# A change to a kernel

A Trainium2 kernel in Tile for eight cores. Each change is traced through the code before it is run; then its result is given, and at the end why.

## The inputs

From the reference program:

~~~python
D_MODEL = 1024
BATCH = 1
SEQ = 512
DEPTH = 1
N_HEADS = 8
HEAD_DIM = 64
N_KV_HEADS = 2
GQA_REP = N_HEADS // N_KV_HEADS
D_ATTN = N_HEADS * HEAD_DIM
D_KV = N_KV_HEADS * HEAD_DIM
D_CONV = D_MODEL - D_ATTN
N_CONV_GROUPS = 8
CONV_K = 3
D_MIX = D_ATTN + D_CONV
CMP_BLOCK = 32
CMP_STRIDE = 16
CMP_HIDDEN = 2 * HEAD_DIM
SEL_BLOCK = 64
N_SEL = 16
WINDOW = 512
Q_BLOCK = 128
N_BUCKETS = 32
MAX_DISTANCE = 128
EPS = 1e-6
NEG = -1e30
FORCE_SCORE = 1e3
IN_SPLITS = (D_ATTN, 6 * D_KV, 3 * N_HEADS, D_ATTN, D_CONV, D_CONV, D_CONV, D_CONV)
IN_COLS = sum(IN_SPLITS)
kernel_name = "hymba_nsa_shortconv_hybrid"
_drawn_inputs = setup_float32
def setup_float32(seed: int = 0) -> dict:
    key = jax.random.key(0)
    ks = jax.random.split(key, 16)
    f32 = jnp.float32
    nrm = lambda k, shape, scale: jax.random.normal(k, shape, f32) * scale
    return {
        "x": nrm(ks[0], (BATCH, SEQ, D_MODEL), 1.0),
        "norm_w": 1.0 + nrm(ks[1], (DEPTH, D_MODEL), 0.01),
        "w_in": nrm(ks[2], (DEPTH, D_MODEL, IN_COLS), D_MODEL ** -0.5),
        "w_ck1": nrm(ks[3], (DEPTH, CMP_BLOCK, HEAD_DIM, CMP_HIDDEN), (CMP_BLOCK * HEAD_DIM) ** -0.5),
        "w_ck2": nrm(ks[4], (DEPTH, CMP_HIDDEN, HEAD_DIM), CMP_HIDDEN ** -0.5),
        "pe_k": nrm(ks[5], (DEPTH, CMP_BLOCK, HEAD_DIM), 0.02),
        "w_cv1": nrm(ks[6], (DEPTH, CMP_BLOCK, HEAD_DIM, CMP_HIDDEN), (CMP_BLOCK * HEAD_DIM) ** -0.5),
        "w_cv2": nrm(ks[7], (DEPTH, CMP_HIDDEN, HEAD_DIM), CMP_HIDDEN ** -0.5),
        "pe_v": nrm(ks[8], (DEPTH, CMP_BLOCK, HEAD_DIM), 0.02),
        "conv_w": nrm(ks[9], (DEPTH, CONV_K, D_CONV), CONV_K ** -0.5),
        "w_out": nrm(ks[10], (DEPTH, D_MIX, D_MODEL), D_MIX ** -0.5),
        "rel_bias": nrm(ks[11], (N_BUCKETS, N_HEADS), 0.5),
        "final_norm_w": 1.0 + nrm(ks[12], (D_MODEL,), 0.01),
    }
def setup_float32(seed=0):
    import zlib
    import numpy as np
    out = dict(_drawn_inputs(seed))
    spreads = {}
    factors = {'norm_w': 6.722,
     'w_ck1': 21.088,
     'w_ck2': 19.969,
     'pe_k': 64.0,
     'pe_v': 64.0,
     'final_norm_w': 33.346,
     'w_cv1': 6.286,
     'w_cv2': 4.923,
     'rel_bias': 8.0}
    for name, (base, spread) in spreads.items():
        noise = np.random.default_rng([zlib.crc32(name.encode()), seed]).standard_normal(out[name].shape)
        drawn = base * np.exp(spread * noise) if base else spread * noise
        out[name] = __import__('jax').numpy.asarray(drawn.astype(out[name].dtype))
    for name, factor in factors.items():
        out[name] = (out[name] * factor).astype(out[name].dtype)
    return out
def setup_inputs():
    return {k: jnp.asarray(v).astype(jnp.bfloat16) for k, v in setup_float32(0).items()}
~~~

## The kernel

This version passes the check below.

~~~python
import math
import ml_dtypes
import numpy as np
import concourse.bass as bass
from concourse import mybir
from concourse.masks import make_identity
from concourse.replica_groups import get_dma_mask_from_physical, logical_to_physical_core_id
BF = mybir.dt.bfloat16
F32 = mybir.dt.float32
AF = mybir.ActivationFunctionType
ALU = mybir.AluOpType
AX = mybir.AxisListType
GROUPS = [list(range(8))]
NEG = -1e30
EPS = 1e-6
def input_shard_spec():
    eight = ("core_a", "core_b", "hbm")
    four = ("core_b", "hbm")
    return {
        "w_ck1": (None, four, None, None),
        "w_cv1": (None, four, None, None),
        "pe_k": (None, four, None),
        "pe_v": (None, four, None),
        "conv_w": (None, None, eight),
        "rel_bias": (None, eight),
    }
def _bucket(n):
    n = np.maximum(n, 0)
    nf = np.maximum(n, 1).astype(np.float32)
    large = 16 + (np.log(nf / np.float32(16)) / np.float32(math.log(8.0)) * np.float32(16)).astype(np.int32)
    return np.where(n < 16, n, np.minimum(large, 31))
def _onehot():
    dist = np.arange(1024) - 512
    onehot = np.zeros((33, 1024), np.float32)
    b = _bucket(dist)
    for i, d in enumerate(dist):
        if d < 0:
            onehot[32, i] = NEG
        else:
            onehot[b[i], i] = 1.0
    return onehot
def _popcount(m):
    return bin(m).count("1")
class _InOrder:
    def __init__(self, tc, engine, dmas):
        self._tc, self._engine, self._last, self._head, self._dmas = tc, engine, None, None, dmas
    def partition_id(self):
        block = self._tc.nc.cur_bb.bb
        n = len(block.instructions)
        pid = self._engine.partition_id()
        for i in block.instructions[n:]:
            if self._last is not None:
                self._tc.add_manual_dep(i, self._last.ins.name,
                                        mybir.DependencyInfo(mybir.DependencyClass.NoSync, mybir.DependencyReason.DATA),
                                        reason="program order")
            self._head = i.name
        self._last = None
        return pid
    def __getattr__(self, name):
        call = getattr(self._engine, name)
        def issue(*args, **kwargs):
            inst = call(*args, **kwargs)
            before = [self._last.ins.name if self._last is not None else self._head]
            if name == "dma_start" and self._dmas:
                before.append(self._dmas[-1].ins.name)
            for b in before:
                if b is not None:
                    self._tc.add_manual_dep(inst.ins, b,
                                            mybir.DependencyInfo(mybir.DependencyClass.NoSync, mybir.DependencyReason.DATA),
                                            reason="program order")
            self._last = inst
            if name == "dma_start":
                self._dmas.append(inst)
            return inst
        return issue
def kernel(tc, ins, outs):
    nc = tc.nc
    bf = ml_dtypes.bfloat16
    quad_np = (np.arange(128)[:, None] % 32 == np.arange(128)[None, :] % 32).astype(np.float32)
    d_onehot = nc.inline_tensor(_onehot().astype(bf), name="onehot_c")
    d_quad = nc.inline_tensor(quad_np, name="quad_c")
    d_vec = nc.dram_tensor("vec_scratch", [1024], BF, kind="Internal")
    x = ins["x"][0]
    w_in = ins["w_in"][0].rearrange("(k p) c -> p k c", p=128)
    out = outs[0][0]
    dmas = []
    pe, ve, ac, sp = (_InOrder(tc, e, dmas) for e in (nc.tensor, nc.vector, nc.scalar, nc.sync))
    gp = nc.gpsimd
    gq = _InOrder(tc, nc.gpsimd, [])
    pid_a = nc.scalar.partition_id()
    pid_s = nc.sync.partition_id()
    def after(inst, other):
        tc.add_manual_dep(inst.ins, other.ins.name,
                          mybir.DependencyInfo(mybir.DependencyClass.Sync, mybir.DependencyReason.DATA), reason="load order")
    with tc.sbuf_pool(name="sb", bufs=1) as sb, tc.psum_pool(name="ps", bufs=1) as pp:
        def psum(dt=F32):
            return pp.tile([128, 512] if dt == F32 else [128, 1024], dt, tag="b", name="pb", bufs=6)
        def psum_long():
            return pp.tile([128, 512], F32, tag="l", name="pl", bufs=2)
        def S(shape, dt, name):
            return sb.tile(shape, dt, name=name)
        ident = S([128, 128], BF, "ident")
        flip = S([128, 128], BF, "flip")
        oneh = S([33, 1024], BF, "oneh")
        rbt = S([33, 1], BF, "rbt")
        one = S([128, 4], F32, "one")
        warm = S([128, 512], BF, "warm")
        land = [S([128, 8, 256], BF, f"land{h}") for h in range(2)]
        ve.memset(one[:], 1.0)
        epst = S([128, 1], F32, "epst")
        ve.memset(epst[:], EPS)
        ve.memset(warm[:], 0.0)
        pid_v = ve.partition_id()
        gp.memset(rbt[32:33, :], 1.0)
        make_identity(nc, ident[:])
        gp.memset(flip[:], 0.0)
        gp.affine_select(out=flip[:], in_=flip[:], compare_op=ALU.not_equal, fill=1.0, base=-127, pattern=[[1, 128]], channel_multiplier=1)
        for h in range(2):
            ve.memset(land[h][:], 0.0)
        xt = [S([128, 1024], BF, f"x{n}") for n in range(4)]
        nwr = S([8, 128], BF, "nwr")
        wA = S([128, 8, 128], BF, "wA")
        wB = S([128, 8, 128], BF, "wB")
        wC = S([128, 8, 4, 64], BF, "wC")
        wZ = S([128, 8, 88], BF, "wZ")
        grp_a, grp_s = pid_a // 4, pid_s // 4
        def load_x(n):
            sp.dma_start(out=xt[n][:], in_=x[n * 128:(n + 1) * 128, :])
        def load_wc(s):
            dst = wC[:, :, s, :] if s < 4 else wZ[:, :, 0:64]
            return sp.dma_start(out=dst, in_=w_in[:, :, bass.ds(pid_s * 64 + (1816 + 512 * s if s < 4 else 1304), 64)])
        load_x(0)
        sp.dma_start(out=nwr[:], in_=ins["norm_w"][0].rearrange("(k p) -> k p", p=128))
        load_x(1)
        ac.dma_start(out=wB[:, :, 64:128], in_=w_in[:, :, bass.ds((pid_a % 4) * 128 + grp_a * 64 + 768, 64)])
        sp.dma_start(out=oneh[:], in_=d_onehot[:])
        sp.dma_start(out=rbt[0:32, :], in_=ins["rel_bias"][:])
        ac.dma_start(out=wB[:, :, 0:64], in_=w_in[:, :, bass.ds(grp_a * 64 + 640, 64)])
        load_x(2)
        load_x(3)
        ac.activation(one[:, 1:2], one[:, 0:1], AF.Sqrt)
        sp.dma_start(out=wA[:, :, 0:64], in_=w_in[:, :, bass.ds(pid_s * 64, 64)])
        sp.dma_start(out=wA[:, :, 64:128], in_=w_in[:, :, bass.ds(grp_s * 64 + 512, 64)])
        w1 = S([128, 8, 128], BF, "w1")
        per = S([8, 2, 64], BF, "per")
        w2 = S([128, 2, 64], BF, "w2")
        cwr = S([3, 64], BF, "cwr")
        def keep_warm(n):
            pw = psum()
            for _ in range(n):
                pe.matmul(pw[:], lhsT=warm[:, 0:128], rhs=warm[:], start=True, stop=True)
        keep_warm(6)
        nw = S([128, 8], F32, "nw")
        wAh = S([128, 8, 128], BF, "wAh")
        wAl = S([128, 8, 128], BF, "wAl")
        wBh = S([128, 8, 128], BF, "wBh")
        xT = S([128, 8, 512], BF, "xT")
        ss = S([128, 4], F32, "ss")
        junk = S([128, 1024], BF, "junk")
        p2 = psum_long()
        p1 = psum_long()
        def nw_bc(k0, k1, w):
            return nw[:, k0:k1].unsqueeze(2).to_broadcast([128, k1 - k0, w])
        def transposes(n):
            px = psum(BF)
            for k in range(8):
                pe.transpose(px[:, k * 128:(k + 1) * 128], xt[n][:, k * 128:(k + 1) * 128], ident[:])
            ve.tensor_copy(xT[:, :, n * 128:(n + 1) * 128], px[:].rearrange("p (k t) -> p k t", k=8))
            ac.activation(junk[:], xt[n][:], AF.Square, accum_out=ss[:, n:n + 1])
        def t2(n):
            for k in range(8):
                pe.matmul(p2[:, n * 128:(n + 1) * 128], lhsT=wBh[:, k, :], rhs=xT[:, k, n * 128:(n + 1) * 128], start=(k == 0), stop=(k == 7))
        transposes(0)
        pn = psum(BF)
        pe.transpose(pn[:, 0:8], nwr[:], ident[0:8, 0:8])
        ve.tensor_copy(nw[:], pn[:, 0:8])
        transposes(1)
        pv = psum()
        for c in range(8):
            pe.matmul(pv[:, c:c + 1], lhsT=oneh[:, c * 128:(c + 1) * 128], rhs=rbt[:], start=True, stop=True)
        keep_warm(2)
        vec = S([128, 8], BF, "vec")
        ve.tensor_copy(vec[:], pv[:, 0:8])
        ve.tensor_tensor(wBh[:, :, 64:128], wB[:, :, 64:128], nw_bc(0, 8, 64), op=ALU.mult)
        gp.tensor_tensor(wBh[:, :, 0:64], wB[:, :, 0:64], nw_bc(0, 8, 64), op=ALU.mult)
        sp.dma_start(out=d_vec[:].rearrange("(c p) -> p c", p=128), in_=vec[:])
        DT = S([128, 512], BF, "DT")
        qlb = S([95, 512], BF, "qlb")
        kb = S([95, 31], BF, "kb")
        sp.dma_start(out=w1[64:128, :, :], in_=ins["w_ck1"][0].rearrange("j d h -> d j h"))
        sp.dma_start(out=w1[0:64, :, :], in_=ins["w_cv1"][0].rearrange("j d h -> d j h"))
        sp.dma_start(out=per[:, 0, :], in_=ins["pe_v"][0])
        sp.dma_start(out=per[:, 1, :], in_=ins["pe_k"][0])
        sp.dma_start(out=cwr[:], in_=ins["conv_w"][0])
        sp.dma_start(out=DT[:], in_=bass.AP(tensor=d_vec, offset=385, ap=[[1, 128], [1, 512]]))
        load_wc(4)
        sp.dma_start(out=wZ[:, :, 64:88], in_=w_in[:, :, 1280:1304])
        sp.dma_start(out=qlb[64:95, :], in_=bass.AP(tensor=d_vec, offset=1, ap=[[16, 31], [1, 512]]))
        transposes(2)
        t2(0)
        transposes(3)
        t2(1)
        t2(2)
        t2(3)
        ms = S([128, 4], F32, "ms")
        sd = S([128, 4], F32, "sd")
        rstd = S([128, 4], F32, "rstd")
        rh = S([128, 2, 4], BF, "rh")
        ve.tensor_scalar(ms[:], ss[:], 1.0 / 1024, EPS, op0=ALU.mult, op1=ALU.add)
        ac.activation(sd[:], ms[:], AF.Sqrt)
        ve.tensor_tensor(wAh[:, 0:4, :], wA[:, 0:4, :], nw_bc(0, 4, 128), op=ALU.mult)
        ve.reciprocal(rstd[:], sd[:])
        ve.tensor_copy(rh[:, 0, :], rstd[:])
        ve.tensor_tensor(rh[:, 1, :], rstd[:], rh[:, 0, :], op=ALU.subtract)
        wAf = S([128, 8, 128], F32, "wAf")
        for c in (slice(0, 4), slice(4, 8)):
            gp.tensor_tensor(wAf[:, c, :], wA[:, c, :], nw_bc(c.start, c.stop, 128), op=ALU.mult)
        kvs = S([128, 512], BF, "kvs")
        kT = S([128, 512], BF, "kT")
        vT = S([128, 512], BF, "vT")
        kv_copy = ac.activation(kvs[64:128, :], p2[64:128, :], AF.Copy)
        for k in range(4, 8):
            ac.activation(wAh[:, k, :], wA[:, k, :], AF.Copy, scale=nw[:, k:k + 1])
        with tc.collective(replica_groups=GROUPS, shared_outs=[kT[:], vT[:]], sems=1, stream="kv") as cc:
            for arm in tc.SwitchCoreId([mybir.EngineType.Pool]):
                r = arm.logical % 8
                base = arm.logical - r
                g4 = base + (r // 4) * 4
                q4 = r % 4
                inc = 0
                dst = (kT if q4 % 2 == 0 else vT)[(q4 // 2) * 64:(q4 // 2) * 64 + 64, :]
                for o in range(4):
                    tgt = logical_to_physical_core_id(g4 + o, arm.node_id_4)
                    mask = get_dma_mask_from_physical(arm.pa.phys, tgt)
                    inc += _popcount(get_dma_mask_from_physical(tgt, arm.pa.phys))
                    cc.remote_dma(dst, kvs[64:128, :], remote_sem=cc.sems[0], pid=tgt % 8, routing_id=arm.pa.rid, dma_engine_mask=mask)
                cc.wait_inc(cc.sems[0], inc, acquire=[kT[:], vT[:]])
        after(load_wc(3), kv_copy)
        load_wc(0)
        load_wc(2)
        load_wc(1)
        sp.dma_start(out=w2[:, 0, :], in_=ins["w_ck2"][0])
        sp.dma_start(out=w2[:, 1, :], in_=ins["w_cv2"][0])
        for c in (slice(0, 4), slice(4, 8)):
            gp.tensor_tensor(wAl[:, c, :], wAf[:, c, :], wAh[:, c, :], op=ALU.subtract)
        for k in range(4):
            pe.matmul(p1[:], lhsT=wAh[:, k, :], rhs=xT[:, k, :], start=(k == 0), stop=False)
        pr = psum()
        for n in range(4):
            for v in range(2):
                pe.matmul(pr[:, n * 128:(n + 1) * 128], lhsT=rh[:, v, n:n + 1].to_broadcast([128, 128]), rhs=ident[:],
                          start=(v == 0), stop=(v == 1))
        for k in range(4, 8):
            pe.matmul(p1[:], lhsT=wAh[:, k, :], rhs=xT[:, k, :], start=False, stop=False)
        rbc = S([128, 512], F32, "rbc")
        ac.activation(rbc[:], pr[:], AF.Copy)
        ac.activation(one[:, 2:3], sd[:, 0:1], AF.Tanh)
        pbb = psum()
        for dl in range(4):
            pe.matmul(pbb[:, (3 - dl) * 128:(4 - dl) * 128], lhsT=DT[:, dl * 128:(dl + 1) * 128], rhs=flip[:], start=True, stop=True)
        BB = S([128, 512], F32, "BB")
        ac.activation(BB[:], pbb[:], AF.Copy)
        ppe = psum(BF)
        pe.transpose(ppe[:, 0:8], per[:].rearrange("j s d -> j (s d)"), ident[0:8, 0:8])
        pcw = psum(BF)
        for hf in range(2):
            pe.transpose(pcw[hf * 64:hf * 64 + 64, 0:3], cwr[:], ident[0:3, 0:3])
        segv = S([64, 8, 32], BF, "segv")
        segk = S([128, 2, 8, 32], BF, "segk")
        gp.memset(segk[64:128, 1], 0.0)
        gp.tensor_copy(kb[64:95, :], flip[0:31, 97:128])
        half = (pid_v % 4) // 2
        odd = (pid_v % 2) * 8
        def windows(t):
            return t[:].rearrange("p (a b) -> p a b", b=16)[:, bass.ds(half, 31), bass.ds(odd, 8)]
        xn = S([128, 8, 512], BF, "xn")
        for k in range(8):
            ve.tensor_scalar(xn[:, k, :], xT[:, k, :], nw[:, k:k + 1], None, op0=ALU.mult)
        rv, p1v, p2v = windows(rbc), windows(p1), windows(p2)
        sg = S([128, 8, 31], F32, "sg")
        qf = S([64, 512], F32, "qf")
        qh = S([128, 512], BF, "qh")
        def q_half(h):
            c = slice(h * 256, h * 256 + 256)
            ve.scalar_tensor_tensor(qh[0:64, c], p1[0:64, c], 0.125, rbc[0:64, c], op0=ALU.mult, op1=ALU.mult)
            ac.activation(qh[64:128, c], qh[0:64, c], AF.Copy)
        ve.tensor_tensor(segv[:, :, 0:31].rearrange("p j c -> p c j"), p2v[0:64], rv[0:64], op=ALU.mult)
        ve.tensor_copy(segk[64:128, 0, :, 31], ppe[64:128, 0:8])
        ve.tensor_copy(segv[:, :, 31], ppe[0:64, 0:8])
        cw = S([128, 3], F32, "cw")
        ve.tensor_scalar(cw[:], pcw[:, 0:3], 0.5, None, op0=ALU.mult)
        dg = S([128, 3, 128], BF, "dg")
        rst = S([128, 256], F32, "rst")
        rst2 = S([128, 256], F32, "rst2")
        ve.tensor_copy(rst[0:64, :], rbc[0:64, 0:256])
        ve.tensor_copy(rst[64:128, :], rbc[64:128, 256:512])
        for j in range(3):
            ve.tensor_scalar(dg[:, j, :], ident[:], cw[:, j:j + 1], None, op0=ALU.mult)
        ks = S([128, 512], BF, "ks")
        vs = S([128, 512], BF, "vs")
        for hf in range(2):
            c = slice(hf * 256, hf * 256 + 256)
            ve.tensor_tensor(ks[:, c], kT[:, c], rbc[:, c], op=ALU.mult)
        for hf in range(2):
            c = slice(hf * 256, hf * 256 + 256)
            gp.tensor_tensor(vs[:, c], vT[:, c], rbc[:, c], op=ALU.mult)
        gp.tensor_tensor(rst2[:], rst[:], rst[:], op=ALU.mult)
        for k in range(8):
            pe.matmul(p1[:], lhsT=wAl[:, k, :], rhs=xT[:, k, :], start=False, stop=(k == 7))
        pq = [None] * 5
        def conv_mm(s, k0=0, k1=8):
            if k0 == 0:
                pq[s] = psum()
            for k in range(k0, k1):
                for hf in range(2):
                    pe.matmul(pq[s][hf * 64:hf * 64 + 64, 0:256], lhsT=wC[:, k, s, :] if s < 4 else wZ[:, k, 0:64], rhs=xn[:, k, hf * 256:(hf + 1) * 256],
                              start=(k == 0), stop=(k == 7))
        mn = S([128, 8], F32, "mn")
        va = S([128, 4, 2, 64], BF, "va")
        den = S([128, 4, 3], F32, "den")
        rc = S([128, 4, 3], F32, "rc")
        cf = S([128, 4, 3], F32, "cf")
        tg = S([128, 4, 3], F32, "tg")
        po = [None, None]
        att = [dict() for _ in range(8)]
        def qk(a):
            i, s = a // 2, a % 2
            nk = (i + 1) * 128
            sl = slice(s * 64, s * 64 + 64)
            att[a]["S"] = psum()
            pe.matmul(att[a]["S"][:, 0:nk], lhsT=qh[sl, i * 128:(i + 1) * 128], rhs=ks[sl, 0:nk], start=True, stop=True)
        def soft_max(a):
            nk = (a // 2 + 1) * 128
            att[a]["N"] = S([128, nk], F32, f"ng{a}")
            ve.tensor_tensor_reduce(att[a]["N"][:], att[a]["S"][:, 0:nk], BB[:, 512 - nk:512], -1.0, 3e38, ALU.add, ALU.min, mn[:, a:a + 1])
        def soft_exp(a):
            i, s = a // 2, a % 2
            att[a]["P"] = S([128, (i + 1) * 128], BF, f"P{a}")
            ac.activation(att[a]["P"][:], att[a]["N"][:], AF.Exp, bias=mn[:, a:a + 1], scale=-1.0, accum_out=den[:, i, s + 1:s + 2])
        def soft(a):
            soft_max(a)
            soft_exp(a)
        def w_rc(i):
            ve.reciprocal(rc[:, i, 1:3], den[:, i, 1:3])
        def w_cf(i):
            ve.scalar_tensor_tensor(cf[:, i, 1:3], tg[:, i, 1:3], 1.0, rc[:, i, 1:3], op0=ALU.add, op1=ALU.mult)
        def w_rows(a):
            i, s = a // 2, a % 2
            att[a]["W"] = S([128, (i + 1) * 128], BF, f"W{a}")
            ve.tensor_scalar(att[a]["W"][:], att[a]["P"][:], cf[:, i, s + 1:s + 2], None, op0=ALU.mult)
        def ptr(a):
            att[a]["T"] = psum(BF)
            for j in range(a // 2 + 1):
                pe.transpose(att[a]["T"][:, j * 128:(j + 1) * 128], att[a]["W"][:, j * 128:(j + 1) * 128], ident[:])
        def evac(a):
            nk = (a // 2 + 1) * 128
            att[a]["PT"] = S([128, nk], BF, f"PT{a}")
            if a == 6:
                ve.tensor_copy(att[a]["PT"][:], att[a]["T"][:, 0:nk])
            else:
                ac.activation(att[a]["PT"][:], att[a]["T"][:, 0:nk], AF.Copy)
        def pvm(a):
            i, s = a // 2, a % 2
            h = i // 2
            if a % 4 == 0:
                po[h] = psum_long()
            for j in range(i + 1):
                pe.matmul(po[h][h * 64:h * 64 + 64, (i % 2) * 128:(i % 2) * 128 + 128], lhsT=va[:, j, s, :], rhs=att[a]["PT"][:, j * 128:(j + 1) * 128],
                          start=(a % 4 == 0 and j == 0), stop=False, tile_position=(0, h * 64))
        u = S([128, 258], BF, "u")
        vc = S([128, 64], BF, "vc")
        pcT = S([128, 512], BF, "pcT")
        gq.memset(vc[:], 0.0)
        gq.memset(pcT[:], 0.0)
        gp.memset(u[0:64, 0:2], 0.0)
        hp = S([128, 62], F32, "hp")
        hall = S([128, 4, 62], F32, "hall")
        zs = S([128, 256], F32, "zs")
        g3 = S([128, 4, 3, 1], F32, "g3")
        tz = S([128, 256], F32, "tz")
        zz = S([128, 256], F32, "zz")
        p1s = S([64, 512], F32, "p1s")
        ve.tensor_tensor(sg[64:128].rearrange("p j c -> p c j"), p1v[64:128], rv[64:128], op=ALU.mult)
        q_half(0)
        ac.activation(p1s[:], p1[0:64, :], AF.Copy, scale=0.125)
        gq.tensor_tensor(qf[:, 0:256], p1s[:, 0:256], rbc[0:64, 0:256], op=ALU.mult)
        ve.tensor_copy(segk[64:128, 0, :, 0:31], sg[64:128])
        pg = psum()
        for n in range(4):
            for k in range(8):
                pe.matmul(pg[:, n * 24:(n + 1) * 24], lhsT=xn[:, k, n * 128:(n + 1) * 128], rhs=wZ[:, k, 64:88], start=(k == 0), stop=(k == 7))
        ve.tensor_tensor(segk[64:128, 1, :, 0:31], sg[64:128], segk[64:128, 0, :, 0:31], op=ALU.subtract)
        ve.tensor_tensor(g3[:], pg[:, 0:96].rearrange("p (n b h) -> p n b h", n=4, h=8)[:, :, :, bass.ds(pid_v, 1)],
                         rstd[:].unsqueeze(2).unsqueeze(3).to_broadcast([128, 4, 3, 1]), op=ALU.mult)
        ac.activation(tg[:], g3[:].rearrange("p n b o -> p n (b o)"), AF.Tanh, scale=0.5)
        qk(0)
        qk(1)
        soft(0)
        phv = psum()
        for j in range(8):
            pe.matmul(phv[:, 0:32], lhsT=w1[0:64, j, :], rhs=segv[:, j, :], start=(j == 0), stop=(j == 7))
        ve.tensor_scalar(hp[:, 31:62], phv[:, 0:31], phv[:, 31:32], None, op0=ALU.add)
        ph = psum()
        for v in range(2):
            for j in range(8):
                pe.matmul(ph[:, 0:32], lhsT=w1[64:128, j, :], rhs=segk[64:128, v, j, :], start=(v == 0 and j == 0), stop=(v == 1 and j == 7))
        qk(2)
        hp_last = ve.tensor_scalar(hp[:, 0:31], ph[:, 0:31], ph[:, 31:32], None, op0=ALU.add)
        soft(1)
        conv_mm(4)
        with tc.collective(replica_groups=GROUPS, shared_outs=[hall[:]], sems=1, stream="hid") as cc:
            for arm in tc.SwitchCoreId([mybir.EngineType.Pool]):
                r = arm.logical % 8
                base = arm.logical - r
                g4 = base + (r // 4) * 4
                inc = 0
                for o in range(4):
                    tgt = logical_to_physical_core_id(g4 + o, arm.node_id_4)
                    mask = get_dma_mask_from_physical(arm.pa.phys, tgt)
                    inc += _popcount(get_dma_mask_from_physical(tgt, arm.pa.phys))
                    cc.remote_dma(hall[:, r % 4, :], hp[:], remote_sem=cc.sems[0], pid=tgt % 8, routing_id=arm.pa.rid, dma_engine_mask=mask)
                cc.wait_inc(cc.sems[0], inc, acquire=[hall[:]])
        wo = S([128, 8, 1024], BF, "wo")
        wo_src = ins["w_out"][0].rearrange("(b r p) c -> b p r c", b=2, p=64)
        for q in range(4):
            for hf in range(2):
                d = sp.dma_start(out=wo[hf * 64:hf * 64 + 64, 2 * q:2 * q + 2, :], in_=wo_src[hf][:, 2 * q:2 * q + 2, :])
                if q == 0 and hf == 0:
                    after(d, hp_last)
        quad = S([128, 128], F32, "quad")
        sp.dma_start(out=quad[:], in_=d_quad[:])
        fwb = S([128, 256], BF, "fwb")
        xres = S([128, 2, 256], BF, "xres")
        for g in range(4):
            sp.dma_start(out=fwb[g * 32:g * 32 + 32, :],
                         in_=ins["final_norm_w"][g * 256:(g + 1) * 256].unsqueeze(0).to_broadcast([32, 256]))
        for g in range(4):
            sp.dma_start(out=xres[g * 32:g * 32 + 32, :, :],
                         in_=x.rearrange("(h r) c -> r h c", h=2)[bass.ds(pid_s * 32, 32), :, g * 256:(g + 1) * 256])
        def conv_evac(s, name):
            t = S([128, 256], F32, name)
            ac.activation(t[:], pq[s][:, 0:256], AF.Copy)
            return t
        q_half(1)
        qk(3)
        soft(2)
        after(gq.tensor_tensor(qf[:, 256:512], p1s[:, 256:512], rbc[0:64, 256:512], op=ALU.mult), hp_last)
        gq.tensor_tensor(qlb[0:64, :], qf[:], qh[0:64, :], op=ALU.subtract)
        qk(4)
        zr = conv_evac(4, "zr")
        gq.tensor_tensor(zs[:], zr[:], rst[:], op=ALU.mult)
        pvt = psum(BF)
        for n in range(4):
            pe.transpose(pvt[:, n * 128:(n + 1) * 128], vs[:, n * 128:(n + 1) * 128], ident[:])
        soft(3)
        conv_mm(3)
        w_rc(0)
        w_cf(0)
        w_rows(0)
        cz = S([128, 256], F32, "cz")
        m1 = S([128, 256], F32, "m1")
        tcz = S([128, 256], F32, "tcz")
        conv_mm(0)
        hs = S([128, 2, 31], F32, "hs")
        ht = S([128, 2, 31], F32, "ht")
        h2 = S([128, 2, 31], F32, "h2")
        hh = S([128, 2, 31], BF, "hh")
        hl = S([128, 2, 31], BF, "hl")
        ve.reduce_sum(hs[:].rearrange("p s c -> p (s c)"), hall[:].rearrange("p s c -> p c s"), axis=AX.X)
        ac.activation(va[:], pvt[:, 0:512].rearrange("p (n s d) -> p n s d", n=4, s=2), AF.Copy)
        ac.activation(ht[:], hs[:], AF.Tanh, scale=0.5)
        soft_max(4)
        w_rows(1)
        ve.scalar_tensor_tensor(h2[:], ht[:], 1.0, hs[:], op0=ALU.add, op1=ALU.mult)
        w_rc(1)
        ve.tensor_copy(hh[:], h2[:])
        w_cf(1)
        ve.tensor_tensor(hl[:], h2[:], hh[:], op=ALU.subtract)
        w_rows(2)
        w_rows(3)
        czr = conv_evac(3, "czr")
        gq.tensor_tensor(cz[:], czr[:], rst[:], op=ALU.mult)
        gq.tensor_tensor(m1[:], czr[:], rst2[:], op=ALU.mult)
        soft_exp(4)
        pk = psum()
        for v, src in enumerate((hh, hl)):
            pe.matmul(pk[0:64, 0:31], lhsT=w2[:, 0, :], rhs=src[:, 0, :], start=(v == 0), stop=(v == 1))
        for v, src in enumerate((hh, hl)):
            pe.matmul(pk[0:31, 64:128], lhsT=src[:, 1, :], rhs=w2[:, 1, :], start=(v == 0), stop=(v == 1))
        qk(5)
        qk(6)
        ptr(0)
        ptr(1)
        khl = S([128, 31], BF, "khl")
        ve.tensor_scalar(kb[0:64, :], pk[0:64, 0:31], 0.5, None, op0=ALU.mult)
        ac.activation(vc[0:31, :], pk[0:31, 64:128], AF.Copy, scale=0.5)
        ve.scalar_tensor_tensor(khl[64:128, :], pk[0:64, 0:31], 0.5, kb[0:64, :], op0=ALU.mult, op1=ALU.subtract)
        ve.tensor_copy(khl[0:64, :], kb[0:64, :])
        ac.activation(tz[:], zs[:], AF.Tanh, scale=0.5)
        gq.tensor_tensor(zz[:], tz[:], zs[:], op=ALU.mult)
        gq.tensor_tensor(zz[:], zz[:], zs[:], op=ALU.add)
        soft(5)
        evac(0)
        evac(1)
        hS = conv_evac(0, "hS")
        hS2 = S([128, 256], F32, "hS2")
        gq.tensor_tensor(hS2[:], hS[:], rst2[:], op=ALU.mult)
        wz = S([128, 256], F32, "wz")
        wzb = S([128, 256], F32, "wzb")
        pc = psum()
        for i in range(4):
            isl = slice(i * 128, (i + 1) * 128)
            o = pc[:, i * 32:i * 32 + 31]
            pe.matmul(o, lhsT=qlb[:, isl], rhs=kb[:], start=True, stop=False)
            pe.matmul(o, lhsT=qh[:, isl], rhs=khl[:], start=False, stop=True)
        soft(6)
        ptr(2)
        ptr(3)
        qk(7)
        conv_mm(2)
        conv_mm(1)
        pcv = pc[:, 0:128].rearrange("p (n c) -> p n c", n=4)[:, :, 0:31]
        mc = S([128, 4], F32, "mc")
        sc = S([128, 4, 31], F32, "sc")
        pcx = S([128, 4, 31], F32, "pcx")
        pcw_ = S([128, 4, 31], BF, "pcw_")
        ve.tensor_reduce(mc[:], pcv, axis=AX.X, op=ALU.max)
        w_rc(2)
        ve.tensor_scalar(mc[:], mc[:], -1e25, None, op0=ALU.max)
        w_cf(2)
        ve.tensor_tensor(sc[:], pcv, mc[:].unsqueeze(2).to_broadcast([128, 4, 31]), op=ALU.subtract)
        ac.activation(pcx[:], sc[:], AF.Exp)
        evac(2)
        ac.activation(tcz[:], cz[:], AF.Tanh, scale=0.5)
        soft(7)
        evac(3)
        ve.reduce_sum(den[:, :, 0], pcx[:], axis=AX.X)
        w_rows(4)
        ve.tensor_scalar(den[:, :, 0], den[:, :, 0], 1e-30, None, op0=ALU.max)
        w_rows(5)
        ve.reciprocal(rc[:, :, 0], den[:, :, 0])
        ve.tensor_tensor(u[:, 2:258], pq[2][:, 0:256], hS2[:], op=ALU.mult)
        ve.scalar_tensor_tensor(cf[:, :, 0], tg[:, :, 0], 1.0, rc[:, :, 0], op0=ALU.add, op1=ALU.mult)
        ve.tensor_copy(u[64:128, 0:2], u[0:64, 256:258])
        ve.tensor_tensor(pcw_[:], pcx[:], cf[:, :, 0:1].to_broadcast([128, 4, 31]), op=ALU.mult)
        pvm(0)
        pvm(1)
        pvm(2)
        pvm(3)
        py = psum()
        for j in range(3):
            pe.matmul(py[:, 0:256], lhsT=dg[:, j, :], rhs=u[:, j:j + 256], start=(j == 0), stop=(j == 2))
        pct = psum(BF)
        for i in range(4):
            pe.transpose(pct[0:31, i * 128:(i + 1) * 128], pcw_[:, i, :], ident[:])
        ac.activation(pcT[0:31, :], pct[0:31, 0:512], AF.Copy)
        ve.scalar_tensor_tensor(wz[:], tcz[:], 1.0, m1[:], op0=ALU.add, op1=ALU.mult)
        w_rc(3)
        ve.tensor_tensor(wzb[:], pq[1][:, 0:256], wz[:], op=ALU.mult)
        w_cf(3)
        def pvc(i):
            h = i // 2
            pe.matmul(po[h][h * 64:h * 64 + 64, (i % 2) * 128:(i % 2) * 128 + 128], lhsT=vc[:], rhs=pcT[:, i * 128:(i + 1) * 128],
                      start=False, stop=(i % 2 == 1), tile_position=(0, h * 64))
        w_rows(6)
        w_rows(7)
        ptr(4)
        ptr(5)
        pvc(0)
        pvc(1)
        ptr(6)
        ptr(7)
        evac(4)
        evac(5)
        evac(7)
        res = [S([128, 256], BF, f"res{h}") for h in range(2)]
        fs, fd, fr = ([S([128, 1], F32, f"{n}{h}") for h in range(2)] for n in ("fs", "fd", "fr"))
        pf = [None, None]
        def open_project(h):
            pf[h] = psum()
            pe.matmul(pf[h][:, 0:256], lhsT=ident[:], rhs=xres[:, h, :], start=True, stop=False)
        def project(h, r0=0, r1=8):
            for r in range(r0, r1):
                for g in range(4):
                    pe.matmul(pf[h][g * 32:g * 32 + 32, 0:256], lhsT=mall[h][:, r, :], rhs=wo[:, r, g * 256:(g + 1) * 256], start=False, stop=(r == 7),
                              tile_position=(0, g * 32))
        def row_sum(h):
            sq = S([128, 256], F32, f"sq{h}")
            ac.activation(sq[:], pf[h][:, 0:256], AF.Square, accum_out=fs[h][:])
            pq2 = psum()
            pe.matmul(pq2[:, 0:1], lhsT=quad[:], rhs=fs[h][:], start=True, stop=True)
            ac.activation(fd[h][:], pq2[:, 0:1], AF.Sqrt, scale=1.0 / 1024, bias=epst[:, 0:1])
        def norm_out(h):
            ve.reciprocal(fr[h][:], fd[h][:])
            ve.scalar_tensor_tensor(res[h][:], pf[h][:, 0:256], fr[h][:], fwb[:], op0=ALU.mult, op1=ALU.mult)
        mix = [S([128, 256], BF, f"mix{h}") for h in range(2)]
        mall = [S([128, 8, 32], BF, f"mall{h}") for h in range(2)]
        def attn_half(h):
            hsl = slice(h * 64, h * 64 + 64)
            ve.scalar_tensor_tensor(mix[h][0:64, :], po[h][hsl, 0:256], 0.25, zz[hsl, :], op0=ALU.mult, op1=ALU.mult)
        def conv_half(h):
            hsl = slice(h * 64, h * 64 + 64)
            ve.tensor_tensor(mix[h][64:128, :], py[hsl, 0:256], wzb[hsl, :], op=ALU.mult)
        def exchange(h):
            with tc.collective(replica_groups=GROUPS, shared_outs=[mall[h][:]], sems=1, stream=f"a2a{h}") as cc:
                inc = cc.remote_dma_broadcast_einops(mall[h][:], mix[h][:].rearrange("p (s f) -> p s f", s=8), remote_sem=cc.sems[0], rearrange="R p S f -> S p R f")
                cc.wait_inc(cc.sems[0], inc, acquire=[mall[h][:]])
        conv_half(0)
        attn_half(0)
        exchange(0)
        evac(6)
        open_project(0)
        pvm(4)
        pvm(5)
        pvm(6)
        pvm(7)
        pvc(2)
        pvc(3)
        conv_half(1)
        attn_half(1)
        exchange(1)
        open_project(1)
        def gather():
            with tc.collective(replica_groups=GROUPS, shared_outs=[land[0][:], land[1][:]], sems=4, stream="out") as cc:
                for arm in tc.SwitchCoreId([mybir.EngineType.Pool]):
                    r = arm.logical % 8
                    base = arm.logical - r
                    p0 = logical_to_physical_core_id(base, arm.node_id_4)
                    mask = get_dma_mask_from_physical(arm.pa.phys, p0)
                    inc = sum(_popcount(get_dma_mask_from_physical(logical_to_physical_core_id(base + o, arm.node_id_4), p0)) for o in range(8))
                    pieces = [(h, c) for h in range(2) for c in range(2)]
                    for h, c in pieces:
                        cc.remote_dma(land[h][c * 64:c * 64 + 64, r, :], res[h][c * 64:c * 64 + 64, :], remote_sem=cc.sems[2 * h + c], pid=p0 % 8, routing_id=arm.pa.rid, dma_engine_mask=mask)
                    if r == 0:
                        for h, c in pieces:
                            cc.wait_inc(cc.sems[2 * h + c], inc, acquire=[land[h][c * 64:c * 64 + 64, :, :]])
        def store(h):
            for g in range(4):
                eng = sp if g % 2 == 0 else ac
                eng.dma_start(out=out[h * 256:(h + 1) * 256, g * 256:(g + 1) * 256].rearrange("(r p) f -> p r f", p=32), in_=land[h][g * 32:g * 32 + 32, :, :])
        ac.activation(one[:, 3:4], one[:, 0:1], AF.Sqrt)
        project(0)
        project(1, 0, 5)
        row_sum(0)
        project(1, 5, 8)
        norm_out(0)
        row_sum(1)
        norm_out(1)
        gather()
        store(0)
        store(1)
~~~

## The check

Each version is built for the chip and then run in the instruction-level simulator with its race detector on. The run must end, and the outputs must be finite and agree with the reference within bounds. A version can fail by a data race, a semaphore race, a deadlock, NaN or inf, wrong values, a read of memory that it has not written, or a refusal by the build. The simulator fills memory that was never written with NaN and refuses most reads of bytes that still belong to an earlier tile. Tile gives a tile its slot at its first write; tiles of one tag take their slots in the order in which the code first writes them, while other ready work may be reordered; a deadlock over slots is found when the kernel is built. The race detector takes semaphore waits and drains, with what follows from them, as order. Queue order serves between TensorE's matmuls and transposes, except in the row-tile case below; on another engine it does not order a compute instruction's write after an earlier compute instruction's read, whatever the distance. It also counts as data races, when nothing orders them, two engines on one PSUM bank and 32-partition quadrant, reads included; two matmuls from different row tiles of one tiling mode into one bank and quadrant; and two Pool instructions in which different Q7 cores both read or both write the same 16 partitions, the cores being counted from each operand's start partition. A wait on an engine's compute instruction covers its earlier compute instructions. Most reads of SBUF or PSUM bytes last written under another tensor's name are refused, padding included.

## Change 1, to the kernel above

~~~diff
--- before.py
+++ after.py
@@ -327,12 +327,16 @@
             i, s = a // 2, a % 2
             nk = (i + 1) * 128
             sl = slice(s * 64, s * 64 + 64)
-            att[a]["S"] = psum()
-            pe.matmul(att[a]["S"][:, 0:nk], lhsT=qh[sl, i * 128:(i + 1) * 128], rhs=ks[sl, 0:nk], start=True, stop=True)
+            if i < 2 and s == 1:
+                att[a]["S"] = att[a - 1]["S2"]
+            else:
+                t = psum()
+                att[a]["S"], att[a]["S2"] = t[:, 0:nk], t[:, 256:256 + min(nk, 256)]
+            pe.matmul(att[a]["S"], lhsT=qh[sl, i * 128:(i + 1) * 128], rhs=ks[sl, 0:nk], start=True, stop=True)
         def soft_max(a):
             nk = (a // 2 + 1) * 128
             att[a]["N"] = S([128, nk], F32, f"ng{a}")
-            ve.tensor_tensor_reduce(att[a]["N"][:], att[a]["S"][:, 0:nk], BB[:, 512 - nk:512], -1.0, 3e38, ALU.add, ALU.min, mn[:, a:a + 1])
+            ve.tensor_tensor_reduce(att[a]["N"][:], att[a]["S"], BB[:, 512 - nk:512], -1.0, 3e38, ALU.add, ALU.min, mn[:, a:a + 1])
         def soft_exp(a):
             i, s = a // 2, a % 2
             att[a]["P"] = S([128, (i + 1) * 128], BF, f"P{a}")
@@ -348,17 +352,30 @@
             i, s = a // 2, a % 2
             att[a]["W"] = S([128, (i + 1) * 128], BF, f"W{a}")
             ve.tensor_scalar(att[a]["W"][:], att[a]["P"][:], cf[:, i, s + 1:s + 2], None, op0=ALU.mult)
-        def ptr(a):
+        def ptr(i):
+            nk = (i + 1) * 128
+            T = psum(BF)
+            for s in range(2):
+                for j in range(i + 1):
+                    pe.transpose(T[:, s * nk + j * 128:s * nk + (j + 1) * 128], att[2 * i + s]["W"][:, j * 128:(j + 1) * 128], ident[:])
+            att[2 * i]["T"] = T
+        def ptr_one(a):
             att[a]["T"] = psum(BF)
             for j in range(a // 2 + 1):
                 pe.transpose(att[a]["T"][:, j * 128:(j + 1) * 128], att[a]["W"][:, j * 128:(j + 1) * 128], ident[:])
-        def evac(a):
+        def evac(i):
+            nk = (i + 1) * 128
+            t = S([128, 2 * nk], BF, f"PT{i}")
+            ac.activation(t[:], att[2 * i]["T"][:, 0:2 * nk], AF.Copy)
+            att[2 * i]["PT"], att[2 * i + 1]["PT"] = t[:, 0:nk], t[:, nk:2 * nk]
+        def evac_one(a):
             nk = (a // 2 + 1) * 128
-            att[a]["PT"] = S([128, nk], BF, f"PT{a}")
-            if a == 6:
-                ve.tensor_copy(att[a]["PT"][:], att[a]["T"][:, 0:nk])
+            t = S([128, nk], BF, f"PTa{a}")
+            if a % 2 == 0:
+                ve.tensor_copy(t[:], att[a]["T"][:, 0:nk])
             else:
-                ac.activation(att[a]["PT"][:], att[a]["T"][:, 0:nk], AF.Copy)
+                ac.activation(t[:], att[a]["T"][:, 0:nk], AF.Copy)
+            att[a]["PT"] = t[:]
         def pvm(a):
             i, s = a // 2, a % 2
             h = i // 2
@@ -482,6 +499,12 @@
         gq.tensor_tensor(cz[:], czr[:], rst[:], op=ALU.mult)
         gq.tensor_tensor(m1[:], czr[:], rst2[:], op=ALU.mult)
         soft_exp(4)
+        hS = conv_evac(0, "hS")
+        hS2 = S([128, 256], F32, "hS2")
+        gq.tensor_tensor(hS2[:], hS[:], rst2[:], op=ALU.mult)
+        ac.activation(tz[:], zs[:], AF.Tanh, scale=0.5)
+        gq.tensor_tensor(zz[:], tz[:], zs[:], op=ALU.mult)
+        gq.tensor_tensor(zz[:], zz[:], zs[:], op=ALU.add)
         pk = psum()
         for v, src in enumerate((hh, hl)):
             pe.matmul(pk[0:64, 0:31], lhsT=w2[:, 0, :], rhs=src[:, 0, :], start=(v == 0), stop=(v == 1))
@@ -490,23 +513,16 @@
         qk(5)
         qk(6)
         ptr(0)
-        ptr(1)
         khl = S([128, 31], BF, "khl")
         ve.tensor_scalar(kb[0:64, :], pk[0:64, 0:31], 0.5, None, op0=ALU.mult)
-        ac.activation(vc[0:31, :], pk[0:31, 64:128], AF.Copy, scale=0.5)
         ve.scalar_tensor_tensor(khl[64:128, :], pk[0:64, 0:31], 0.5, kb[0:64, :], op0=ALU.mult, op1=ALU.subtract)
         ve.tensor_copy(khl[0:64, :], kb[0:64, :])
-        ac.activation(tz[:], zs[:], AF.Tanh, scale=0.5)
-        gq.tensor_tensor(zz[:], tz[:], zs[:], op=ALU.mult)
-        gq.tensor_tensor(zz[:], zz[:], zs[:], op=ALU.add)
+        ac.activation(vc[0:31, :], pk[0:31, 64:128], AF.Copy, scale=0.5)
+        evac(0)
         soft(5)
-        evac(0)
-        evac(1)
-        hS = conv_evac(0, "hS")
-        hS2 = S([128, 256], F32, "hS2")
-        gq.tensor_tensor(hS2[:], hS[:], rst2[:], op=ALU.mult)
         wz = S([128, 256], F32, "wz")
         wzb = S([128, 256], F32, "wzb")
+        ptr(1)
         pc = psum()
         for i in range(4):
             isl = slice(i * 128, (i + 1) * 128)
@@ -514,8 +530,6 @@
             pe.matmul(o, lhsT=qlb[:, isl], rhs=kb[:], start=True, stop=False)
             pe.matmul(o, lhsT=qh[:, isl], rhs=khl[:], start=False, stop=True)
         soft(6)
-        ptr(2)
-        ptr(3)
         qk(7)
         conv_mm(2)
         conv_mm(1)
@@ -530,26 +544,22 @@
         w_cf(2)
         ve.tensor_tensor(sc[:], pcv, mc[:].unsqueeze(2).to_broadcast([128, 4, 31]), op=ALU.subtract)
         ac.activation(pcx[:], sc[:], AF.Exp)
-        evac(2)
+        evac(1)
         ac.activation(tcz[:], cz[:], AF.Tanh, scale=0.5)
         soft(7)
-        evac(3)
         ve.reduce_sum(den[:, :, 0], pcx[:], axis=AX.X)
         w_rows(4)
         ve.tensor_scalar(den[:, :, 0], den[:, :, 0], 1e-30, None, op0=ALU.max)
         w_rows(5)
         ve.reciprocal(rc[:, :, 0], den[:, :, 0])
+        ve.scalar_tensor_tensor(cf[:, :, 0], tg[:, :, 0], 1.0, rc[:, :, 0], op0=ALU.add, op1=ALU.mult)
+        ve.tensor_tensor(pcw_[:], pcx[:], cf[:, :, 0:1].to_broadcast([128, 4, 31]), op=ALU.mult)
         ve.tensor_tensor(u[:, 2:258], pq[2][:, 0:256], hS2[:], op=ALU.mult)
-        ve.scalar_tensor_tensor(cf[:, :, 0], tg[:, :, 0], 1.0, rc[:, :, 0], op0=ALU.add, op1=ALU.mult)
         ve.tensor_copy(u[64:128, 0:2], u[0:64, 256:258])
-        ve.tensor_tensor(pcw_[:], pcx[:], cf[:, :, 0:1].to_broadcast([128, 4, 31]), op=ALU.mult)
         pvm(0)
         pvm(1)
         pvm(2)
         pvm(3)
-        py = psum()
-        for j in range(3):
-            pe.matmul(py[:, 0:256], lhsT=dg[:, j, :], rhs=u[:, j:j + 256], start=(j == 0), stop=(j == 2))
         pct = psum(BF)
         for i in range(4):
             pe.transpose(pct[0:31, i * 128:(i + 1) * 128], pcw_[:, i, :], ident[:])
@@ -564,15 +574,16 @@
                       start=False, stop=(i % 2 == 1), tile_position=(0, h * 64))
         w_rows(6)
         w_rows(7)
-        ptr(4)
-        ptr(5)
+        ptr(2)
+        py = psum()
+        for j in range(3):
+            pe.matmul(py[:, 0:256], lhsT=dg[:, j, :], rhs=u[:, j:j + 256], start=(j == 0), stop=(j == 2))
         pvc(0)
         pvc(1)
-        ptr(6)
-        ptr(7)
-        evac(4)
-        evac(5)
-        evac(7)
+        ptr_one(6)
+        ptr_one(7)
+        evac(2)
+        evac_one(7)
         res = [S([128, 256], BF, f"res{h}") for h in range(2)]
         fs, fd, fr = ([S([128, 1], F32, f"{n}{h}") for h in range(2)] for n in ("fs", "fd", "fr"))
         pf = [None, None]
@@ -608,7 +619,7 @@
         conv_half(0)
         attn_half(0)
         exchange(0)
-        evac(6)
+        evac_one(6)
         open_project(0)
         pvm(4)
         pvm(5)
~~~

### Trace

1. Hunks in the diff's order.
- `qk`: for `a` = 1 and 3 the score tile is no longer a fresh `psum()` (tag `b`, six slots) but `att[a - 1]["S2"]`, columns 256 onward of the even head's tile.
- `soft_max`: reads the stored access pattern.
- `ptr(i)`/`evac(i)`: two heads share one bf16 PSUM tile and one `PT` tile; `ptr_one`/`evac_one` serve `a` = 6, 7.
- `hS`, `hS2`, `tz`, `zz` move ahead of `pk`.
- `ptr(0)` covers both heads; the `vc` copy and `evac(0)` move; `ptr(1)` goes before `pc`.
- `ptr(2)`, `ptr(3)`, `evac(2)`, `evac(3)` of the old numbering go; `evac(1)` stays after `pcx`.
- The `cf[:, :, 0]` and `pcw_` lines go before the `u` lines; `py` goes after the new `ptr(2)`.
- The tail uses `ptr_one(6)`, `ptr_one(7)`, `evac(2)`, `evac_one(7)`, later `evac_one(6)`.

2. Shapes in `qk`. `a` = 0: `nk` = 128, S = columns 0:128, S2 = 256:384. `a` = 1: S = 256:384, width 128, matching `ks[sl, 0:128]`. `a` = 2: `nk` = 256, S = 0:256, S2 = 256:512; `a` = 3 uses 256:512. `a` = 4: `nk` = 384, and its S2 is never used. `a` = 6, 7: `nk` = 512, a tile each. All slices stay within 512 fp32, which is one 2 KiB bank. No bounds fault.

3. Does `start=True` of `qk(1)` destroy the scores of `qk(0)`? The Trainium skill (PSUM page) says that such a matmul clears the written bits of the bank, not its data. `qk(0)` is a single matmul with `stop=True` and nothing accumulates onto it afterwards. The values of 0:128 survive, and the columns are disjoint.

4. Can VectorE read the shared bank while TensorE writes it? The code writes `qk(0)`, `qk(1)`, then `soft(0)`, and later `soft(1)`. Dependencies within one tile are kept per bank, so `soft_max(0)` follows both matmuls. The second pair is `qk(2)`, then `qk(3)`, then `soft(2)`, `soft(3)`; again both writes precede the first read. No cross-engine collision.

5. Are the two matmuls into that bank ordered with each other? With `sl = slice(s * 64, s * 64 + 64)`, `qk(0)` takes `lhsT=qh[0:64, 0:128]` and `rhs=ks[0:64, 0:128]`: contraction 64, row tile starting at row 0. `qk(1)` takes `qh[64:128, 0:128]` and `ks[64:128, 0:128]`: contraction 64, row tile starting at row 64. Both have 64 rows by 128 columns, one tiling mode. Both outputs cover partitions 0 to 127, so all four quadrants of one bank are common. Disjoint columns do not help, since the rule goes by bank and quadrant. The TensorE page takes the row group from the operand's start partition, and the PSUM page states that different row tiles cannot access one bank at the same time and that software must synchronise them.

6. Does anything stand between `qk(0)` and `qk(1)`? On the TensorE queue they are adjacent: `qk(0)`, `qk(1)`, then the `phv` matmuls. `_InOrder` adds only a `NoSync` dependency, which gives issue order. `qk(1)` also needs `qh[64:128, 0:256]`, written by `ac.activation(qh[64:128, c], qh[0:64, c], AF.Copy)`. That ScalarE copy depends on VectorE's `q_half(0)` write, not on `qk(0)`, so a wait on it orders nothing after `qk(0)`. `ks` comes from VectorE before both. Between two TensorE instructions Tile provides queue order only, which does not serve across row tiles. The pair is unordered on every schedule. Before the change each head had its own `psum()`, hence two live tiles in two banks.

7. The second pair: `qk(2)` (row tile 0) is followed by `ph`-independent work `conv_mm(4)`, and `qk(3)` awaits ScalarE's copy of the second half. The same hazard of row tiles 0 and 64 exists in that bank; whether some wait chain happens to order it need not be settled, as step 6 stands.

8. Would a slot deadlock at the build come earlier? Tag `b` in TensorE order from `pg`: `pg`, S0/1, `phv`, `ph`, S2/3, `pq4`, S4, `pvt`, `pq3`, `pq0`, `pk`, S5, S6, T0, T1, `pc`, S7, `pq2`, `pq1`, `pct`, T2, `py`, T6, T7, `pf0`, `pf1`, then the two row-sum tiles.
- The six `pg` to `pq4` fit. S4 needs a release: `pg` goes with `g3`, `phv` and `ph` with the `hp` writes, none needing later TensorE work.
- At `pc` the live set is at most `pk`, S5, S6, T0, T1, `pc`: six. S7 needs one more: `khl` and `vc` release `pk`, `evac(0)` releases T0, both fed by earlier matmuls.
- At `pq1`: S6, T1, `pc`, S7, `pq2`, `pq1`; S6 goes with `soft_max(6)`.
- `pct`, T2, `py`, T6, T7 follow once `sc`, `soft(7)`, `evac(1)`, `u` and `wzb` have read. At the tail `py`, T6, `pf0`, and later `py`, `pf0`, `pf1`, coexist with room.
No cycle appears.

9. Pair transposes. `ptr(2)`: `nk` = 384, so columns 0:768 of 1024 bf16. `ptr(1)`: 0:512. `evac(i)` reads 0:2·`nk` after all transposes and stores both halves; `pvm` indexes `PT` per head with `j * 128`, up to `nk`. All contract 128 rows, so no row tiles differ. The PSUM reads are on ScalarE or VectorE, which may read bf16 there.

10. Moved lines. `zs` is written before `tz`; `pq[0]` is complete before `hS`; `rst2` is written early. `pcw_` has `pcx`, `tg` and `rc` ahead of it. `u` keeps its order and `py` still comes after it. `PT` bytes in total are unchanged, so SBUF space does not grow. These close.

11. Weighing: shapes, slots, values and moved reads hold. The certain fault is `qk(0)` and `qk(1)`: row tiles 0 and 64 of one mode writing one bank and the same quadrants with queue order only. The build should pass, and the race detector should report this pair as a data race.

Verdict before the run: it fails with a data race (chance of passing: 4 in 100).

### Result

The version failed with a data race.

~~~text
concourse.bass_interp.WorkerRaceCondition: Worker process crashed during simulation: 5 (exit code 1), 6 (exit code 1), 7 (exit code 1), 8 (exit code 1)
Worker 5 raised bass_rust.PsumBankConflict: PSUM bank conflict (core 4): PE WRITE(pb_3008) and the earlier PE WRITE(pb_3008) both use PSUM bank 5, partitions 0-31, and nothing orders them: the earlier instruction is PE instruction #290 and engine PE is only synchronized with PE instructions through #224. PSUM collision: two Tensor Engine matmuls from different row tiles (stationary operands at SBUF partitions 0 and 64, tiling mode 64x128) write the same PSUM bank quadrant (partitions 0-127 and 0-127) without ordering. The PE array runs different row tiles of one tiling mode concurrently; on tr [cut]
Prior Instruction I-3009 :  PE Matmult out=[dt.float32@pb_3008_set:[[512, 128], [1, 128]]] in=[dt.bfloat16@ks_2932_set:[[512, 64], [1, 128]], dt.bfloat16@qh_2918_set:[[512, 64], [1, 128]]] start_tensor_calc=True stop_tensor_calc=True tile_size=(64, 128) tile_position=(0, 0) ldweights=False  layer=timed_kernel
Current Instruction I-3010 :  PE Matmult out=[dt.float32@pb_3008_set+256:[[512, 128], [1, 128]]] in=[dt.bfloat16@ks_2932_set+32768:[[512, 64], [1, 128]], dt.bfloat16@qh_2918_set+32768:[[512, 64], [1, 128]]] start_tensor_calc=True stop_tensor_calc=True tile_size=(64, 128) tile_position=(64, 0) ldweights=False  update:S[PE_88]+=2 layer=timed_kernel
Prior Instruction Traceback:
File "kernel.py", line 413, in kernel
qk(0)
File "kernel.py", line 335, in qk
pe.matmul(att[a]["S"], lhsT=qh[sl, i * 128:(i + 1) * 128], rhs=ks[sl, 0:nk], start=True, stop=True)
File "kernel.py", line 62, in issue
inst = call(*args, **kwargs)
~~~

## Trying a fix

Steps 5 and 6 found it: I-3009 is `qk(0)` and I-3010 `qk(1)`, row tiles 0 and 64 of mode 64x128, both writing `pb_3008`, bank 5. PE #290 lies past the synchronised #224. Separate banks remove both shared pairs, `qk(2)`/`qk(3)` included, without needing a wait.

~~~diff
--- before.py
+++ after.py
@@ -328,9 +328,5 @@
             nk = (i + 1) * 128
             sl = slice(s * 64, s * 64 + 64)
-            if i < 2 and s == 1:
-                att[a]["S"] = att[a - 1]["S2"]
-            else:
-                t = psum()
-                att[a]["S"], att[a]["S2"] = t[:, 0:nk], t[:, 256:256 + min(nk, 256)]
+            att[a]["S"] = psum()[:, 0:nk]
             pe.matmul(att[a]["S"], lhsT=qh[sl, i * 128:(i + 1) * 128], rhs=ks[sl, 0:nk], start=True, stop=True)
         def soft_max(a):
~~~

Each score matmul gets its own live bank, so row tiles 0 and 64 no longer meet; a reused slot waits for its reader. Two more tiles of tag `b` are the new risk. Walked in code order, at most five are live, around `pq1`: T1, `pc`, S7, `pq2`, `pq1`, against six slots. Paired transposes contract 128 rows and the moved copies keep their producers ahead. A hidden fault in those later lines is the remaining doubt. Chance of passing: 90 in 100.

The patched version passed the check.

The run confirms that the fault is gone and that the kept changes hold together in the simulator; the patched version was not run on a chip. The patch cures the fault by giving each `qk` call its own bank, and adds no wait. It gives up only the change's sharing of score banks; the paired transposes and the moved lines stay. No run tested any of those hunks alone.

## Why change 1 failed

The deciding rule is in the check's text and on the Trainium skill's PSUM page: matmuls from different row tiles of one tiling mode must not write one bank and quadrant unordered, and disjoint columns do not help. Before the change, `psum()` in every `qk` call protected these lines, since two live tiles never share a bank. A chip would be harmed: the skill measured error 1004 at 4 or more fp32 columns per matmul, and each writes 128 here.

The trace in hindsight. Steps 5 and 6 decided it. Step 7 is false in "`qk(3)` awaits ScalarE's copy of the second half": `qk(3)` has `i` = 1 and reads `qh[64:128, 128:256]`, inside the first half 0:256 that `q_half(0)` writes. `qk(5)` is the first to need ScalarE's copy of the second half. The sharing of one tile by `qk(2)` and `qk(3)` is a likely second conflict, which no run reported; the patched version lacks it.

The word "head" in steps 1, 6 and 9 is wrong: a core works on one head (its query columns are `bass.ds(pid_s * 64, 64)`), and `s` picks one of that head's two key sets, partitions 0:64 or 64:128 of `ks`. Step 1 is also false in "`evac(1)` stays after `pcx`": the old `evac(1)` stood before `pc`, and the new one takes the place of the old `evac(2)`.

The patched version passes, so in the simulator the pair transposes and moved lines of steps 9 and 10 hold. The slot count of step 8 was for the shared score tiles; with two tiles more, the patched version also builds without a deadlock.

To carry over. When two matmul outputs are packed into one PSUM bank and share a 32-partition quadrant, compare the start partitions of their stationary operands: with different row tiles of one tiling mode, disjoint columns and queue order do not make the writes safe. A TensorE wait for the earlier matmul's completion or an explicit TensorE drain between them, or separate banks, makes them safe.
